# A change to a kernel

A Trainium2 kernel in raw Bass. Each change is traced through the code before it is run; then its result is given, and at the end why.

## The inputs

From the reference program:

~~~python
D_MODEL = 1024
BATCH = 1
SEQ = 1024
DEPTH = 1
D_CONV = D_MODEL // 2
D_ATTN = D_MODEL - D_CONV
D_MIX = D_CONV + D_ATTN
HEAD_DIM = 64
N_HEADS = D_ATTN // HEAD_DIM
CONV_GROUPS = D_CONV // HEAD_DIM
CONV_WIDTH = 3
ROPE_DIM = HEAD_DIM // 4
ROPE_THETA = 500000.0
N_IDX_HEADS = 8
IDX_DIM = 64
TOPK_MAX = 256
Q_BLOCK = 128
EPS = 1e-6
kernel_name = "hybrid_conv_dsa_parallel_heads"
SPLIT_SIZES = [D_CONV, D_CONV, D_CONV, D_CONV,
               D_ATTN, D_ATTN, D_ATTN, D_ATTN,
               N_IDX_HEADS * IDX_DIM, IDX_DIM, N_IDX_HEADS]
D_IN = sum(SPLIT_SIZES)
_drawn_inputs = setup_inputs
def setup_inputs(seed: int = 0) -> dict:
    key = jax.random.key(seed)
    ks = jax.random.split(key, 14)
    f32 = jnp.float32
    x = jax.random.normal(ks[0], (BATCH, SEQ, D_MODEL), f32)
    c = jax.random.normal(ks[1], (BATCH, D_MODEL), f32)
    offsets = jax.random.randint(ks[2], (BATCH, 1), 0, 1024, dtype=jnp.int32)
    positions = (jnp.arange(SEQ, dtype=jnp.int32)[None, :] + offsets).astype(jnp.int32)
    w_ada = jax.random.normal(ks[3], (D_MODEL, 3 * D_MODEL), f32) * (0.5 * D_MODEL ** -0.5)
    b_ada = jax.random.normal(ks[4], (3 * D_MODEL,), f32) * 0.1
    norm_in = 1.0 + 0.05 * jax.random.normal(ks[5], (D_MODEL,), f32)
    w_in = jax.random.normal(ks[6], (D_MODEL, D_IN), f32) * (D_MODEL ** -0.5)
    conv_w = jax.random.normal(ks[7], (CONV_WIDTH, D_CONV), f32) * (CONV_WIDTH ** -0.5)
    conv_b = jax.random.normal(ks[8], (D_CONV,), f32) * 0.02
    gn_conv = 1.0 + 0.05 * jax.random.normal(ks[9], (D_CONV,), f32)
    gn_attn = 1.0 + 0.05 * jax.random.normal(ks[10], (D_ATTN,), f32)
    w_out = jax.random.normal(ks[11], (D_MIX, D_MODEL), f32) * (D_MIX ** -0.5)
    norm_f = 1.0 + 0.05 * jax.random.normal(ks[12], (D_MODEL,), f32)
    return {"x": x, "c": c, "positions": positions, "w_ada": w_ada, "b_ada": b_ada,
            "norm_in": norm_in, "w_in": w_in, "conv_w": conv_w, "conv_b": conv_b,
            "gn_conv": gn_conv, "gn_attn": gn_attn, "w_out": w_out, "norm_f": norm_f}
def setup_inputs(seed=0):
    import zlib
    import numpy as np
    out = dict(_drawn_inputs(seed))
    spreads = {}
    factors = {'conv_b': 8.0, 'gn_conv': 7.071, 'gn_attn': 7.071}
    for name, (base, spread) in spreads.items():
        noise = np.random.default_rng([zlib.crc32(name.encode()), seed]).standard_normal(out[name].shape)
        drawn = base * np.exp(spread * noise) if base else spread * noise
        out[name] = __import__('jax').numpy.asarray(drawn.astype(out[name].dtype))
    for name, factor in factors.items():
        out[name] = (out[name] * factor).astype(out[name].dtype)
    return out
~~~

## The kernel

This version passes the check below. Parts that the changes do not touch are left out, as marked.

~~~python
from contextlib import ExitStack
import numpy as np
import concourse.bass as bass
from concourse import mybir
P = 128
D = 1024
S = 1024
KT = D // P
NB = S // P
HD = 64
NH = 8
NIH = 8
NT = 4
ROPE = 16
TOPK = 256
ROUND = 8
HALF = 512
# ... lines 18 to 33 left out
V_FREQ, V_SIGN, V_EPS, V_COLS = 56, 57, 58, 64
def two_pi_parts():
    left, parts = 2 * np.pi, []
    for _ in range(3):
        m, e = np.frexp(left)
# ... lines 39 to 46 stand in the diff
STARTS = {s: 512 * i for i, s in enumerate(("cb", "cc", "cu", "cz", "aq", "ak", "av", "az", "iq"))}
# ... lines 48 to 57 stand in the diff
        ("cu", 0): [("vt", 3)],
    }
    for t in range(NT):
        n = UNIT[("cz", t)] + 1
        after.setdefault(UNITS[n], []).append(("cn", t))
    out = []
    for n, u in enumerate(UNITS):
        out.append(("unit", n))
# ... lines 66 to 74 stand in the diff
HALVINGS = 10
# ... lines 76 to 84 left out
def build(nc, a):
    with ExitStack() as ctx:
        base = 16512
        used = [0]
        def at(name, shape, dt, kb):
            off = base + int(kb * 1024)
            assert off % 32 == 0
            return nc.alloc_sbuf_tensor_at(name, shape, dt, offset=off)
        def sem(name):
            return ctx.enter_context(nc.semaphore(name))
        arena = ctx.enter_context(nc.sbuf_tensor("arena", [P, 207 * 256], F32))
        hH = at("hH", [P, KT, S], F32R, 0)
        hL = at("hL", [P, KT, S], F32R, 32)
        wo = at("wo", [P, KT, D], F32, 32)
        raw = at("raw", [P, NRAW, KT, P], F32, 64)
        wH = at("wH", [P, 2, KT, P], F32R, 76)
        wL = at("wL", [P, 2, KT, P], F32R, 84)
        bias = at("bias", [P, 36 * P], BF16, 92)
        score = at("score", [P, 33 * P], F32, 93.5)
        identF = at("identF", [P, P], F32, 110)
# ... lines 105 to 112 left out
        lo, step, hi, cand, count, good, need, most = (srch[:, NI * k:NI * k + NI] for k in range(8))
# ... lines 114 to 124 left out
        xin = at("xin", [P, NB, D], F32, 113)
# ... lines 126 to 148 stand in the diff
        convc = at("convc", [P, S], F32, 145)
# ... lines 150 to 168 left out
        delta = at("delta", [16, NB], F32, 188)
# ... lines 170 to 179 stand in the diff
        normf = at("normf", [P, D], F32, 101)
        xe = at("xe", [P, 2, D], F32, 121)
        oe = at("oe", [P, 2, D], F32, 129)
        te = at("te", [P, 2, D], F32, 137)
# ... lines 184 to 194 stand in the diff
        s_ones = sem("s_ones"); s_csilu = sem("s_csilu"); s_sumsq = sem("s_sumsq")
# ... lines 196 to 199 left out
        s_red = sem("s_red"); s_trig = sem("s_trig"); s_tab = sem("s_tab")
        s_raw = [sem(f"s_raw{i}") for i in range(NRAW)]
# ... lines 202 to 210 stand in the diff
        s_range = sem("s_range"); s_halve = sem("s_halve"); s_count = sem("s_count"); s_need = sem("s_need")
# ... lines 212 to 217 left out
        s_stack = [sem(f"s_stack{i}") for i in range(2)]
# ... lines 219 to 226 left out
        s_gacc = sem("s_gacc"); s_gp = sem("s_gp"); s_grow = sem("s_grow"); s_gout = sem("s_gout")
        s_gate = sem("s_gate"); s_nf = sem("s_nf"); s_bg = sem("s_bg")
        s_yH = sem("s_yH"); s_yL = sem("s_yL"); s_op = sem("s_op"); s_og = sem("s_og")
        s_xe = [sem("s_xe0"), sem("s_xe1")]
        s_res = sem("s_res"); s_fsq = sem("s_fsq"); s_fv = sem("s_fv"); s_fs = sem("s_fs")
# ... lines 232 to 239 stand in the diff
        def bias_of(i):
            o = (i * (i + 1) // 2) * P
            return bias[:, o:o + (i + 1) * P]
        def rows(h):
            return slice(HD * (h % 2), HD * (h % 2) + HD)
# ... lines 245 to 251 left out
        SLOTS = []
# ... lines 253 to 260 left out
        SLOT_AT = {u: n for n, u in enumerate(SLOTS)}
        def prob_of(sb, b):
            o = sum(4 * sb + x + 1 for x in range(b)) * P
# ... lines 264 to 274 stand in the diff
            engine.tensor_tensor(hL[:, kt, :], xT[:, kt, :], hH[:, kt, :].bitcast(F32), ALU.subtract).then_inc(done, 1)
        block = ctx.enter_context(nc.Block())
        @block.sync
        def _(sp):
            sp.dma_start(vec[:], a["vecs"]).then_inc(s_const, 16)
            sp.dma_start(identF[:], a["ident_f"]).then_inc(s_const, 16)
            sp.dma_start(pairs[:], a["pairs"]).then_inc(s_const, 16)
            def load(n):
# ... lines 283 to 289 stand in the diff
            for kt in range(KT):
# ... lines 291 to 302 left out
            def load_gate(kt):
                if kt >= 4:
                    sp.wait_ge(s_gacc, kt - 3)
                sp.dma_start(gw[:, kt % 4, :], w_ada[kt, :, 2 * D:3 * D]).then_inc(s_gw[kt % 4], 16)
# ... lines 307 to 394 stand in the diff
                if h == 2:
                    for ct in range(KT):
                        sp.dma_start(wo[:, ct, :], a["w_out"][P * ct:P * ct + P, :]).then_inc(s_wo, 16)
            sp.wait_ge(s_tp, len(CH))
            sp.dma_start(normf[:], a["norm_f"].rearrange("(o n) -> o n", o=1).broadcast_to([P, D])).then_inc(s_nf, 16)
# ... lines 400 to 411 left out
        def _(pe):
            pe.wait_ge(s_const, 16 * 3)
            for kt in range(KT):
# ... lines 415 to 418 left out
                for t in range(NB):
                    mm = pe.transpose(two(2 * (kt % 4))[:, P * t:P * t + P], xin[:, t, P * kt:P * kt + P], identF[:])
                mm.then_inc(s_xtp, 1)
            pe.wait_ge(s_acc, KT)
            pe.wait_ge(s_ones, 1)
            pe.wait_ge(s_xt, KT)
            for j in range(2 * KT):
                mm = pe.matmul(ps[:, 0, j:j + 1], acc[:, P * j:P * j + P], onesF[:], start=(j == 0), stop=True,
# ... lines 427 to 433 stand in the diff
                    pe.wait_ge(s_evac, n - 1)
                if n == 0:
                    pe.wait_ge(s_h, 1)
# ... lines 437 to 444 stand in the diff
                            if kt in HL_POOL:
# ... lines 446 to 454 stand in the diff
                            scored += 1
                mm.then_inc(s_unit, 1)
            def index_scores(i, h):
                n = (i + 1) * P
# ... lines 459 to 475 stand in the diff
                    unit(n)
# ... lines 477 to 483 stand in the diff
                    pe.wait_ge(s_iw, 1)
                    for half in range(2):
                        mm = pe.matmul(ps[0:1, 4 + half, :], onesF[:], gacc[:, HALF * half:HALF * half + HALF], start=True, stop=True)
                    mm.then_inc(s_gp, 1)
                elif kind == "vt":
# ... lines 489 to 493 left out
                    for b in range(NB):
                        mm = pe.transpose(two(4 + 2 * (n % 2))[:, P * b:P * b + P], vst[:, n % 2, P * b:P * b + P], identF[:])
                    mm.then_inc(s_vt, 1)
                elif kind == "cn":
# ... lines 498 to 502 left out
                    for half in range(2):
                        mm = pe.matmul(ps[:, 4 + half, :], pairs[:], conv0[:, HALF * half:HALF * half + HALF], start=True, stop=True)
# ... lines 505 to 619 left out
        def _(act):
            A = nc.scalar.activation
# ... lines 622 to 629 left out
            A(rstd, sumsq, ACT.Sqrt).then_inc(s_std, 1)
            for kt in range(KT):
                act.wait_ge(s_xtp, kt + 1)
                A(xT[:, kt, :], two(2 * (kt % 4)), ACT.Copy).then_inc(s_xt, 1)
            def split_high(n):
# ... lines 635 to 642 stand in the diff
                act.wait_ge(s_h, kt + 1)
                A(hH[:, kt, :], xT[:, kt, :], ACT.Copy).then_inc(s_hH, 1)
            def evacuate(n):
                sec, t = UNITS[n]
# ... lines 647 to 660 stand in the diff
                elif sec == "cc":
# ... lines 662 to 665 left out
                    A(convc[:], src, ACT.Copy).then_inc(s_evac, 1)
                elif sec == "cu":
                    if t == 0:
                        act.wait_ge(s_vt, NT)
# ... lines 670 to 686 stand in the diff
                  scale=vec[:, V_CW + 8 + t:V_CW + 9 + t]).then_inc(s_cvt, 1)
                A(conv1[:], convs[:, 1:1 + S], ACT.Copy, scale=vec[:, V_CW + 4 + t:V_CW + 5 + t]).then_inc(s_cvt, 1)
                act.wait_ge(s_cvy, 2 * t + 1)
                A(conv1[:], convs[:, 0:S], ACT.Copy, scale=vec[:, V_CW + t:V_CW + 1 + t]).then_inc(s_cvt, 1)
# ... lines 691 to 693 left out
            A(tabS[:], ang[:], ACT.Sin).then_inc(s_trig, 1)
            A(turns[:], ang[:], ACT.Abs).then_inc(own_act, 1)
            act.wait_ge(s_red, 2)
            A(tabC[:], turns[:], ACT.Sin).then_inc(s_trig, 1)
# ... lines 698 to 714 stand in the diff
                        act.wait_ge(s_idx, u + 1)
                        if u >= 2:
# ... lines 717 to 724 stand in the diff
                    for g in range(2):
                        A(VV[:, :, 2 * n + g, HD * g:HD * g + HD], src[:, :, g, :], ACT.Copy).then_inc(s_vh, 1)
                    for g in range(2):
                        mm = A(vfull[:, :, 2 * n + g, HD - HD * g:2 * HD - HD * g], src[:, :, g, :], ACT.Copy)
                    mm.then_inc(s_v, 1)
                elif kind == "cn":
                    act.wait_ge(s_cvp, n + 1)
# ... lines 732 to 746 stand in the diff
# ... lines 747 to 749 left out
                A(prob_of(sb, i % 4), two(2 * (u % 2))[:, 0:(i + 1) * P], ACT.Exp, bias=nmx[:, u:u + 1], scale=-1.0,
# ... lines 751 to 824 left out
        def _(dve):
            v = nc.vector
            chain = [0]
            def link(ins):
                chain[0] += 1
                ins.then_inc(own_dve, 1)
                dve.wait_ge(own_dve, chain[0])
# ... lines 832 to 871 left out
            v.tensor_scalar(turns[:], turns[:], -1.0, float(np.pi / 2), ALU.mult, ALU.add).then_inc(s_red, 1)
# ... lines 873 to 884 stand in the diff
            wg = wsgn[:].rearrange("p b h -> p (b h)")
            link(v.tensor_scalar(wg, iwp, 0.0, 2.0, ALU.is_ge, ALU.mult))
            link(v.tensor_scalar(wg, wg, 1.0, None, ALU.subtract))
            v.scalar_tensor_tensor(wf, iwp, IDX_SCALE, wg, ALU.mult, ALU.mult).then_inc(s_iw, 1)
            def gate_sum(kt):
                dve.wait_ge(s_gw[kt % 4], 16 * (kt // 4 + 1))
                if kt == 0:
                    v.tensor_scalar(gacc[:], gw[:, 0, :], csilu[:, 0:1], None, ALU.mult).then_inc(s_gacc, 1)
                else:
# ... lines 894 to 914 stand in the diff
                    u = NIH * (i - 2) + h
# ... lines 916 to 918 left out
                    else:
                        dve.wait_ge(s_score, u)
                        v.scalar_tensor_tensor(score_of(i), relu[:, u % 2, 0:n], wsgn[:, i, h:h + 1], score_of(i),
                                               ALU.mult, ALU.add).then_inc(s_score, 1)
                b = i - IDX_BLOCKS[0]
# ... lines 924 to 929 stand in the diff
                link(v.tensor_scalar(step, step, 0.5, None, ALU.mult))
                link(v.memset(hi, -TAKEN))
                dve.wait_ge(s_caus, NI)
                with dve.Fori(0, HALVINGS):
                    v.tensor_tensor(cand, lo, step, ALU.add).then_inc(s_halve, 1)
# ... lines 935 to 967 left out
            def top_keys(i):
# ... lines 969 to 971 left out
                with dve.Fori(0, dve.value_load(rounds[0:1, b:b + 1], min_val=1, max_val=TOPK // ROUND)):
# ... lines 973 to 981 left out
# ... lines 982 to 988 stand in the diff
# ... lines 989 to 992 left out
            def row_max(u):
                i = u % NB
                dve.wait_ge(s_lg, u + 1)
                src = two(2 * (u % 2))[:, 0:(i + 1) * P]
# ... lines 997 to 1095 left out
        @block.gpsimd
# ... lines 1097 to 1105 stand in the diff
            for kt in HL_POOL:
                low_h(g, pool, kt, s_hLp)
# ... lines 1108 to 1119 stand in the diff
                        pool.wait_ge(s_cvt, 3 * t + 2)
                        g.tensor_tensor(conv0[:], conv0[:], conv1[:], ALU.add).then_inc(s_cvy, 1)
# ... lines 1122 to 1127 left out
                elif kind == "idx":
                    pool.wait_ge(s_score, NIH * (n - 1))
                    pool.wait_ge(s_range, 2 * (n - 1))
# ... lines 1131 to 1138 stand in the diff
                    g.tensor_tensor(convb[:], convb[:], conv1[:], ALU.mult).then_inc(own_pool, 1)
# ... lines 1140 to 1154 left out
                if kind == "vt":
                    for e in range(2):
                        pool.wait_ge(s_vh, 2 * n + e + 1)
                        pool.wait_ge(s_v, n + 1)
                        o = HD - HD * e
# ... lines 1160 to 1168 stand in the diff
                    z = ya[:, t, HALF * half:HALF * half + HALF]
                    if t:
                        pool.wait_ge(s_yn, t)
                    mm = g.tensor_tensor(ysq[half][:], z, z, ALU.mult)
                mm.then_inc(s_ysq, 1)
            def pair_scale(t):
                for half in range(2):
                    z = ya[:, t, HALF * half:HALF * half + HALF]
                    pool.wait_ge(s_yrs, 2 * t + half + 1)
                    mm = g.tensor_tensor(z, z, ysq[half][:], ALU.mult)
# ... lines 1179 to 1192 left out
INPUTS = ("x", "positions", "w_ada", "w_out", "norm_f", "b_gate", "w_ik", "w_units", "vecs", "ident_f",
          "pairs", "sel", "delta")
def kernel(x, c, positions, w_ada, b_ada, norm_in, w_in, conv_w, conv_b, gn_conv, gn_attn, w_out, norm_f):
    import concourse.bacc as bacc
    from concourse.bass_utils import run_bass_kernel_spmd
# ... lines 1198 to 1204 stand in the diff
    for at, v in ((V_C, c), (V_NORM, norm_in), (V_BSH, b_ada[:D]), (V_BSC, b_ada[D:2 * D]), (V_CW, conv_w),
                  (V_CB, conv_b), (V_GC, gn_conv), (V_GA, gn_attn)):
# ... lines 1207 to 1218 stand in the diff
        "sel": np.where(np.arange(16)[:, None] // NB == np.arange(P)[None, :] // HD, HD * EPS, 0.0).astype(np.float32),
        "delta": (np.arange(16)[:, None] % NB == np.arange(NB)[None, :]).astype(np.float32),
# ... lines 1221 to 1223 left out
    aps = {k: nc.dram_tensor("in_" + k, arrays["in_" + k].shape, mybir.dt.from_np(arrays["in_" + k].dtype),
                             kind="ExternalInput").ap() for k in INPUTS}
# ... lines 1226 to 1228 left out
~~~

## The check

Each version is built for the chip and then run in the instruction-level simulator with its race detector on. The run must end, and the outputs must be finite and agree with the reference within bounds. A version can fail by a data race, a semaphore race, a deadlock, NaN or inf, wrong values, a read of memory that it has not written, or a refusal by the build. The simulator fills memory that was never written with NaN and refuses most reads of bytes that still belong to an earlier tile.

## Change 1, to the kernel above

~~~diff
--- before.py
+++ after.py
@@ -39,8 +39,8 @@
         parts.append(float(np.round(m * 256) / 256 * 2.0 ** e))
         left -= parts[-1]
     return parts + [float(left)]
-UNITS = ([("ik", 0)] + [("aq", t) for t in range(NT)] + [("iq", t) for t in range(NT)]
-         + [("ak", t) for t in range(NT)] + [("av", t) for t in range(NT)]
+UNITS = ([("ik", 0)] + [("iq", t) for t in range(NT)] + [("aq", 0), ("ak", 0)]
+         + [("aq", t) for t in range(1, NT)] + [("ak", t) for t in range(1, NT)] + [("av", t) for t in range(NT)]
          + [(s, t) for t in range(NT) for s in ("cc", "cu", "cb", "cz")] + [("az", t) for t in range(NT)])
 NU = len(UNITS)
 UNIT = {u: n for n, u in enumerate(UNITS)}
@@ -48,10 +48,11 @@
 NRAW = 2
 def schedule():
     after = {
-        ("aq", 0): [("iwt", 0)],
-        ("aq", 3): [("gate", 0)],
-        ("ak", 2): [("idx", 2), ("idx", 3)],
-        ("ak", 3): [("idx", 4), ("idx", 5), ("idx", 6), ("idx", 7)],
+        ("iq", 0): [("iwt", 0)],
+        ("iq", 3): [("gate", 0)],
+        ("aq", 0): [("idx", 2), ("idx", 3)],
+        ("ak", 0): [("idx", 4), ("idx", 5)],
+        ("aq", 1): [("idx", 6), ("idx", 7)],
         ("av", 2): [("vt", 0)],
         ("av", 3): [("vt", 1)],
         ("cc", 0): [("vt", 2)],
@@ -66,9 +67,27 @@
         out += after.get(u, [])
     return out
 SCHEDULE = schedule()
-EARLY = UNIT[("av", 0)]
-SPLITS = {("unit", UNIT[("iq", 1)]): "aq", ("unit", UNIT[("ak", 1)]): "iq", ("unit", UNIT[("cc", 0)]): "ak"}
-SCORES_IN = {UNIT[("ak", 3)]: (2, 8), UNIT[("av", 0)]: (4, 0), UNIT[("av", 1)]: (6, 0)}
+TURNED = [u for u in UNITS if u[0] in ("iq", "aq", "ak")]
+TURN_AT = {u: m for m, u in enumerate(TURNED)}
+NR = HD - ROPE
+IQ0 = TOPK
+HIGHS = {}
+for _u in TURNED:
+    HIGHS.setdefault(UNITS[UNIT[_u] + 1] if _u[1] == 0 else _u, []).append(TURN_AT[_u])
+SPILLS = {}
+for _u in TURNED:
+    SPILLS.setdefault(UNIT[_u] + (3 if _u[1] == 0 else 2), []).append(TURN_AT[_u])
+def pieces(t):
+    out, j = [], P * (t - 1)
+    while j < P * t:
+        h, d = divmod(j, NR)
+        n = min(NR - d, P * t - j)
+        out.append((h, ROPE + d, j - P * (t - 1), n))
+        j += n
+    return out
+def spilled(m):
+    return 16 * sum(4 if TURNED[x][1] == 0 else 2 * len(pieces(TURNED[x][1])) for x in range(m % 2, m + 1, 2))
+SCORES_IN = {UNIT[("ak", 0)]: (2, 4), UNIT[("aq", 1)]: (4, 0), UNIT[("aq", 2)]: (6, 0)}
 HL_POOL = (2, 5)
 IDX_BLOCKS = range(TOPK // P, NB)
 NI = len(IDX_BLOCKS)
@@ -126,23 +145,23 @@
         xT = at("xT", [P, KT, S], F32, 145)
         wa = [at(f"wa{i}", [P, 2 * D], F32, kb) for i, kb in enumerate((177, 185, 93, 101))]
         acc = at("acc", [P, 2 * D], F32, 193)
-        iqs = at("iqs", [P, NIH, S], F32R, 113)
+        iqs = at("iqs", [P, NIH, S - IQ0], F32R, 113)
         iks1 = at("iks1", [P, S], F32R, 145)
         iks2 = at("iks2", [P, S], F32R, 149)
-        Taqk = at("Taqk", [P, NT, S], F32, 153)
-        Tiq = at("Tiq", [P, NT, S], F32, 93.5)
-        T = {"iq": Tiq, "aq": Taqk, "ak": Taqk}
-        cx = at("cx", [P, S], F32, 169)
-        cs = at("cs", [P, S], F32, 173)
+        T = [at(f"T{i}", [P, S], F32, kb) for i, kb in enumerate((153, 157))]
+        swap = at("swap", [P, S], F32, 161)
+        Tik = at("Tik", [P, S], F32, 165)
+        kiH = at("kiH", [P, S], F32R, 137)
+        kiL = at("kiL", [P, S], F32R, 141)
         tabC = at("tabC", [P, S], F32, 177)
         tabS = at("tabS", [P, S], F32, 181)
-        Tik = at("Tik", [P, S], F32, 185)
         hlH = [at(f"hlH{i}", [P, S], F32R, kb) for i, kb in enumerate((189, 72))]
         hlL = [at(f"hlL{i}", [P, S], F32R, kb) for i, kb in enumerate((193, 185))]
         relu = at("relu", [P, 2, S], F32, 197)
         posi = at("posi", [P, S], I32, 169)
         ang = at("ang", [P, S], F32, 173)
         turns = at("turns", [P, S], F32, 189)
+        swapk = at("swapk", [P, S], F32, 197)
         VV = at("VV", [P, NB, NH, 2 * HD], F32R, 113)
         vfull = at("vfull", [P, NB, NH, 2 * HD], F32, 113)
         vst = at("vst", [P, 2, S], F32, 145)
@@ -170,10 +189,10 @@
         dT = at("dT", [16, P], F32, 188.25)
         ya = at("ya", [P, NT, S], F32, 64)
         ysq = [at(f"ysq{i}", [P, HALF], F32, kb) for i, kb in enumerate((186, 205))]
-        gw = at("gw", [P, 4, D], F32, 113)
-        gacc = at("gacc", [P, D], F32, 129)
-        bgate = at("bgate", [1, D], F32, 133)
-        grow = at("grow", [1, D], F32, 137)
+        gw = at("gw", [P, 4, D], F32, 93.5)
+        gacc = at("gacc", [P, D], F32, 201)
+        bgate = at("bgate", [1, D], F32, 169)
+        grow = at("grow", [1, D], F32, 173)
         gate = at("gate", [P, D], F32, 106)
         yH = [at(f"yH{i}", [P, KT, P], F32R, kb) for i, kb in enumerate((145, 153, 161, 113))]
         yL = [at(f"yL{i}", [P, KT, P], F32R, kb) for i, kb in enumerate((149, 157, 165, 117))]
@@ -184,11 +203,9 @@
         ps = ctx.enter_context(nc.psum_tensor("ps", [P, 8, HALF], F32))
         def two(b):
             return ps[:, b:b + 2, :].rearrange("p b n -> p (b n)")
-        dx = nc.dram_tensor("rope_x", [3, NH, ROPE, S], F32).ap()
-        dp = nc.dram_tensor("rope_partner", [3, NH, ROPE, S], F32).ap()
-        dr = nc.dram_tensor("rope_rotated", [3, NH, ROPE, S], F32).ap()
+        diq = nc.dram_tensor("turned_iq", [2, NIH, ROPE, S - IQ0], F32).ap()
         dgate = nc.dram_tensor("gate_row", [D], F32).ap()
-        dqk = nc.dram_tensor("qk_halves", [2, 2, NT, P, S], F32).ap()
+        dqk = nc.dram_tensor("qk_halves", [2, 2, NH, HD, S], F32).ap()
         s_const = sem("s_const"); s_pos = sem("s_pos")
         s_x = [sem(f"s_x{t}") for t in range(NB)]
         s_wa = [sem(f"s_wa{i}") for i in range(4)]
@@ -202,9 +219,9 @@
         s_wH = sem("s_wH"); s_wL = sem("s_wL")
         s_unit = sem("s_unit"); s_evac = sem("s_evac")
         s_iwt = sem("s_iwt"); s_iw = sem("s_iw")
-        s_cx = sem("s_cx"); s_rot = sem("s_rot"); s_back = sem("s_back"); s_bounce = sem("s_bounce")
+        s_rot = sem("s_rot"); s_iqr = sem("s_iqr")
         s_kiH = sem("s_kiH"); s_kiL = sem("s_kiL"); s_kidup = sem("s_kidup")
-        s_splH = sem("s_splH"); s_splL = sem("s_splL")
+        s_splH = sem("s_splH"); s_splL = sem("s_splL"); s_splP = sem("s_splP")
         s_spill = [sem("s_spill0"), sem("s_spill1")]
         s_idx = sem("s_idx"); s_relu = sem("s_relu"); s_score = sem("s_score")
         s_caus = sem("s_caus"); s_round = sem("s_round"); s_mask = sem("s_mask")
@@ -232,8 +249,6 @@
         s_fin = sem("s_fin")
         s_out = [sem("s_out0"), sem("s_out1")]
         own_act = sem("own_act"); own_dve = sem("own_dve"); own_pool = sem("own_pool")
-        SECT = {"aq": 0, "iq": 1, "ak": 2}
-        NBOUNCE = 6
         def score_of(i):
             o = (i * (i + 1) // 2 - 3) * P
             return score[:, o:o + (i + 1) * P]
@@ -264,11 +279,17 @@
             return prob[sb][:, o:o + (4 * sb + b + 1) * P]
         def slot_bank(u):
             return 4 + SLOT_AT[u] % 2
-        def section_low(engine, waits, sec, t):
-            m = NT * SECT[sec] + t
+        def cols_of(m):
+            return slice(IQ0, S) if TURNED[m][0] == "iq" else slice(0, S)
+        def turned_low(engine, waits, m, done):
             waits.wait_ge(s_splH, m + 1)
-            engine.tensor_tensor(hlL[m % 2][:], T[sec][:, t, :], hlH[m % 2][:].bitcast(F32),
-                                 ALU.subtract).then_inc(s_splL, 1)
+            c = cols_of(m)
+            engine.tensor_tensor(hlL[m % 2][:, c], T[m % 2][:, c], hlH[m % 2][:, c].bitcast(F32), ALU.subtract).then_inc(done, 1)
+        def wait_low(waits, m):
+            if m < NT:
+                waits.wait_ge(s_splL, m + 1)
+            else:
+                waits.wait_ge(s_splP, m + 1 - NT)
         def low_h(engine, waits, kt, done):
             waits.wait_ge(s_h, kt + 1)
             waits.wait_ge(s_hH, kt + 1)
@@ -283,7 +304,7 @@
                 if NRAW <= n < NU + NRAW:
                     sp.wait_ge(s_wL, n - NRAW + 1)
                 if n == 0:
-                    sp.dma_start(raw[:, 0, :, 0:72], a["w_ik"]).then_inc(s_raw[0], 16)
+                    sp.dma_start(raw[:, 0, :, :], a["w_ik"]).then_inc(s_raw[0], 16)
                 else:
                     sp.dma_start(raw[:, n % NRAW, :, :], a["w_units"][n - 1]).then_inc(s_raw[n % NRAW], 16)
             w_ada = a["w_ada"].rearrange("(k p) n -> k p n", p=P)
@@ -307,88 +328,68 @@
             sp.wait_ge(s_xt, KT)
             for kt in range(4):
                 load_gate(kt)
-            sp.dma_start(bgate[:], a["b_gate"].rearrange("(o n) -> o n", o=1)).then_inc(s_bg, 16)
-            def rope_out(sec):
-                sp.wait_ge(s_evac, UNIT[(sec, NT - 1)] + 1)
-                k = SECT[sec]
-                for odd in range(2):
-                    b = HD * odd
-                    for (lo, n, dst, to) in ((0, 16, dx, 0), (0, 8, dp, 8), (8, 8, dp, 0)):
-                        sp.dma_start(dst[k, odd::2, to:to + n, :].rearrange("t r s -> r t s"),
-                                     T[sec][b + lo:b + lo + n, :, :]).then_inc(s_bounce, 16)
-                sp.wait_ge(s_bounce, 16 * NBOUNCE * (k + 1) + 32 * k)
-                sp.wait_ge(s_back, 16 if k == 0 else 16 + 32 * k)
-                sp.dma_start(cx[:], dx[k].rearrange("h r s -> (h r) s")).then_inc(s_cx, 16)
-                sp.dma_start(cs[:], dp[k].rearrange("h r s -> (h r) s")).then_inc(s_cx, 16)
-            def rope_back(sec):
-                k = SECT[sec]
-                sp.wait_ge(s_rot, k + 2)
-                sp.dma_start(dr[k].rearrange("h r s -> (h r) s"), cx[:]).then_inc(s_bounce, 32)
-                sp.wait_ge(s_bounce, (16 * NBOUNCE + 32) * (k + 1))
-                for odd in range(2):
-                    sp.dma_start(T[sec][HD * odd:HD * odd + ROPE, :, :],
-                                 dr[k, odd::2, :, :].rearrange("t r s -> r t s")).then_inc(s_back, 16)
-            def spill(sec):
-                for t in range(NT):
-                    m = NT * SECT[sec] + t
-                    sp.wait_ge(s_splH, m + 1)
-                    sp.wait_ge(s_splL, m + 1)
-                    for half, src in enumerate((hlH[m % 2], hlL[m % 2])):
-                        if sec == "iq":
-                            for odd in range(2):
-                                sp.dma_start(iqs[HD * half:HD * half + HD, 2 * t + odd, :].bitcast(F32),
-                                             src[HD * odd:HD * odd + HD, :].bitcast(F32)).then_inc(s_spill[m % 2], 16)
-                        else:
-                            sp.dma_start(dqk[("aq", "ak").index(sec), half, t], src[:].bitcast(F32)).then_inc(s_spill[m % 2], 32)
+            def spill(m):
+                sec, t = TURNED[m]
+                sp.wait_ge(s_splH, m + 1)
+                wait_low(sp, m)
+                for half, src in enumerate((hlH[m % 2][:].bitcast(F32), hlL[m % 2][:].bitcast(F32))):
+                    if t == 0:
+                        for g in range(2):
+                            rows = src[HD * g:HD * g + HD, cols_of(m)]
+                            if sec == "iq":
+                                dst = diq[half, :, 8 * g:8 * g + 8, :]
+                            else:
+                                dst = dqk[("aq", "ak").index(sec), half, :, 8 * g:8 * g + 8, :]
+                            sp.dma_start(dst, rows).then_inc(s_spill[m % 2], 16)
+                    else:
+                        for h, d, row, k in pieces(t):
+                            rows = src[row:row + k, cols_of(m)]
+                            if sec == "iq":
+                                dst = iqs[HD * half + d:HD * half + d + k, h, :].bitcast(F32)
+                            else:
+                                dst = dqk[("aq", "ak").index(sec), half, h, d:d + k, :]
+                            sp.dma_start(dst, rows).then_inc(s_spill[m % 2], 16)
             for kind, n in SCHEDULE:
                 if kind != "unit":
                     continue
                 if 1 <= n < NU - NRAW:
                     load(n + NRAW)
-                if UNITS[n] == ("aq", 0):
-                    sp.wait_ge(s_evac, 1)
-                    sp.wait_ge(s_tab, 1)
-                    sp.dma_start(cx[0:16, :], Tik[0:16, :]).then_inc(s_cx, 16)
-                    sp.dma_start(cs[0:8, :], Tik[8:16, :]).then_inc(s_cx, 16)
-                    sp.dma_start(cs[8:16, :], Tik[0:8, :]).then_inc(s_cx, 16)
-                    sp.wait_ge(s_rot, 1)
-                    sp.dma_start(Tik[0:16, :], cx[0:16, :]).then_inc(s_back, 16)
-                if UNITS[n] == ("aq", 1):
+                if UNITS[n] == ("iq", 0):
+                    sp.dma_start(bgate[:], a["b_gate"].rearrange("(o n) -> o n", o=1)).then_inc(s_bg, 16)
+                if UNITS[n] == ("iq", 1):
+                    for src, dst, ready in ((kiH, iks1, s_kiH), (kiL, iks2, s_kiL)):
+                        sp.wait_ge(ready, 1)
+                        for o in (0, HD):
+                            sp.dma_start(dst[o:o + 8, :].bitcast(F32), src[0:8, :].bitcast(F32)).then_inc(s_kidup, 16)
+                            sp.dma_start(dst[o + 8:o + HD, :].bitcast(F32), src[HD:HD + 56, :].bitcast(F32)).then_inc(s_kidup, 16)
+                if UNITS[n] == ("iq", 2):
                     for kt in range(4, KT):
                         load_gate(kt)
-                if UNITS[n] == ("iq", 0):
+                for m in SPILLS.get(n, ()):
+                    spill(m)
+                if UNITS[n] == ("aq", 0):
+                    sp.wait_ge(s_spill[0], spilled(0))
+                    for half in range(2):
+                        sp.dma_start(iqs[HD * half:HD * half + ROPE, :, :].bitcast(F32),
+                                     diq[half].rearrange("h r s -> r h s")).then_inc(s_iqr, 16)
+                if UNITS[n] == ("aq", 1):
                     sp.wait_ge(s_grow, 1)
                     sp.dma_start(dgate.rearrange("(o n) -> o n", o=1), grow[:]).then_inc(s_gout, 16)
-                if UNITS[n] == ("aq", 2):
-                    sp.wait_ge(s_kiH, 1)
-                    sp.dma_start(iks1[HD:P, :].bitcast(F32), iks1[0:HD, :].bitcast(F32)).then_inc(s_kidup, 16)
-                    sp.wait_ge(s_kiL, 1)
-                    sp.dma_start(iks2[HD:P, :].bitcast(F32), iks2[0:HD, :].bitcast(F32)).then_inc(s_kidup, 16)
-                sec, t = UNITS[n]
-                if sec in SECT and t == NT - 1:
-                    rope_out(sec)
-                if UNITS[n] in (("iq", 0), ("ak", 0), ("av", 2)):
-                    rope_back({"iq": "aq", "ak": "iq", "av": "ak"}[sec])
-                if UNITS[n] == ("ak", 2):
-                    sp.wait_ge(s_gout, 16)
-                if UNITS[n] in (("iq", 2), ("ak", 2), ("cu", 0)):
-                    spill({"iq": "aq", "ak": "iq", "cu": "ak"}[sec])
             sp.wait_ge(s_cvn, NT)
             sp.wait_ge(s_mask, NI)
             sp.dma_start(gate[:], dgate.rearrange("(o n) -> o n", o=1).broadcast_to([P, D])).then_inc(s_gate, 16)
             for i in range(2):
-                sp.wait_ge(s_spill[i], 16 * (4 * 2 + 4 * 4))
+                sp.wait_ge(s_spill[i], spilled(len(TURNED) - 2 + i))
             for h in range(NH):
                 if h == 2:
                     sp.wait_ge(s_unit, NU)
                 if h >= 2:
                     sp.wait_ge(s_lg, NB * (h - 1))
-                t, r = h // 2, rows(h)
                 for i, dst in enumerate((qs, ks1, ks2)):
                     for half in range(2):
                         part = half if i == 0 else i - 1
                         sp.dma_start(dst[h % 2][HD * half:HD * half + HD, :].bitcast(F32),
-                                     dqk[min(i, 1), part, t, r, :]).then_inc(s_stack[h % 2], 16)
+                                     dqk[min(i, 1), part, h, :, :]).then_inc(s_stack[h % 2], 16)
                 if h == 0:
                     sp.dma_start(sel[:], a["sel"]).then_inc(s_delta, 16)
                     sp.dma_start(delta[:], a["delta"]).then_inc(s_delta, 16)
@@ -427,7 +428,7 @@
                                skip_group_check=True)
             mm.then_inc(s_modp, 1)
             def unit(n):
-                m = 72 if n == 0 else P
+                w = (S - IQ0) // 2 if UNITS[n][0] == "iq" else HALF
                 pe.wait_ge(s_wH, n + 1)
                 pe.wait_ge(s_wL, n + 1)
                 if n >= 2:
@@ -437,8 +438,8 @@
                 b, first = SCORES_IN.get(n, (0, 0))
                 scored = 0
                 for half in range(2):
-                    out = ps[0:m, 2 * (n % 2) + half, :]
-                    cols = slice(HALF * half, HALF * half + HALF)
+                    out = ps[:, 2 * (n % 2) + half, 0:w]
+                    cols = slice(S - w * (2 - half), S - w * (1 - half))
                     for kt in range(KT):
                         if n == 0 and half == 0:
                             pe.wait_ge(s_hH, kt + 1)
@@ -446,9 +447,9 @@
                                 pe.wait_ge(s_hLp, HL_POOL.index(kt) + 1)
                             else:
                                 pe.wait_ge(s_hL, kt + 1 - sum(k < kt for k in HL_POOL))
-                        pe.matmul(out, wH[:, n % 2, kt, 0:m], hH[:, kt, cols], start=(kt == 0), stop=False)
-                        pe.matmul(out, wH[:, n % 2, kt, 0:m], hL[:, kt, cols], start=False, stop=False)
-                        mm = pe.matmul(out, wL[:, n % 2, kt, 0:m], hH[:, kt, cols], start=False, stop=(kt == KT - 1))
+                        pe.matmul(out, wH[:, n % 2, kt, :], hH[:, kt, cols], start=(kt == 0), stop=False)
+                        pe.matmul(out, wH[:, n % 2, kt, :], hL[:, kt, cols], start=False, stop=False)
+                        mm = pe.matmul(out, wL[:, n % 2, kt, :], hH[:, kt, cols], start=False, stop=(kt == KT - 1))
                         at_step = KT * half + kt + 1
                         while b and at_step > first and scored * (2 * KT - first) < 2 * NIH * (at_step - first):
                             index_scores(b + scored // NIH, scored % NIH)
@@ -459,17 +460,19 @@
                 u = NIH * (i - 2) + h
                 if u == 0:
                     pe.wait_ge(s_grow, 1)
-                    pe.wait_ge(s_kidup, 32)
-                    pe.wait_ge(s_spill[0], 64 * 4)
-                    pe.wait_ge(s_spill[1], 64 * 4)
+                    pe.wait_ge(s_kidup, 16 * 8)
+                    pe.wait_ge(s_iqr, 32)
+                    pe.wait_ge(s_spill[0], spilled(2))
+                    pe.wait_ge(s_spill[1], spilled(3))
                     pe.wait_ge(s_iw, 1)
                 if u >= 2:
                     pe.wait_ge(s_relu, u - 1)
                 dst = two(4 + 2 * (u % 2))
                 for o in range(0, n, HALF):
                     e = min(n, o + HALF)
-                    pe.matmul(dst[:, o:e], iqs[:, h, P * i:P * i + P], iks1[:, o:e], start=True, stop=False)
-                    mm = pe.matmul(dst[:, o:e], iqs[:, h, P * i:P * i + P], iks2[:, o:e], start=False, stop=True)
+                    q = iqs[:, h, P * i - IQ0:P * i - IQ0 + P]
+                    pe.matmul(dst[:, o:e], q, iks1[:, o:e], start=True, stop=False)
+                    mm = pe.matmul(dst[:, o:e], q, iks2[:, o:e], start=False, stop=True)
                 mm.then_inc(s_idx, 1)
             for kind, n in SCHEDULE:
                 if kind == "unit":
@@ -477,7 +480,7 @@
                 elif kind == "iwt":
                     pe.wait_ge(s_evac, 1)
                     for b in range(NB):
-                        mm = pe.transpose(ps[:, 4, NIH * b:NIH * b + NIH], Tik[64:72, P * b:P * b + P], identF[64:72, 64:72])
+                        mm = pe.transpose(ps[:, 4, NIH * b:NIH * b + NIH], Tik[32:40, P * b:P * b + P], identF[32:40, 32:40])
                     mm.then_inc(s_iwt, 1)
                 elif kind == "gate":
                     pe.wait_ge(s_gacc, KT)
@@ -635,8 +638,7 @@
                 act.wait_ge(s_raw[n % NRAW], 16 * (n // NRAW + 1))
                 if n >= 2:
                     act.wait_ge(s_unit, n - 1)
-                m = 72 if n == 0 else P
-                A(wH[:, n % 2, :, 0:m], raw[:, n % NRAW, :, 0:m], ACT.Copy).then_inc(s_wH, 1)
+                A(wH[:, n % 2, :, :], raw[:, n % NRAW, :, :], ACT.Copy).then_inc(s_wH, 1)
             split_high(0)
             split_high(1)
             for kt in range(KT):
@@ -647,14 +649,31 @@
                 act.wait_ge(s_unit, n + 1)
                 src = two(2 * (n % 2))
                 if sec == "ik":
-                    A(Tik[0:72, :], src[0:72, :], ACT.Copy).then_inc(s_evac, 1)
-                elif sec in SECT:
-                    if sec == "ak" and t == 0:
-                        act.wait_ge(s_splL, NT)
-                    A(T[sec][:, t, :], src, ACT.Copy).then_inc(s_evac, 1)
+                    A(Tik[:], src, ACT.Copy)
+                    A(swapk[0:HD, :], src[HD:P, :], ACT.Copy)
+                    A(swapk[HD:P, :], src[0:HD, :], ACT.Copy).then_inc(s_evac, 1)
+                elif UNITS[n] in TURN_AT:
+                    m = TURN_AT[UNITS[n]]
+                    if m >= 2:
+                        wait_low(act, m - 2)
+                    out, halves = T[m % 2][:, cols_of(m)], src
+                    if sec == "iq":
+                        out = out.rearrange("p (b n) -> p b n", b=2)
+                        halves = ps[:, 2 * (n % 2):2 * (n % 2) + 2, 0:(S - IQ0) // 2]
+                    mm = A(out, halves, ACT.Copy)
+                    if t == 0:
+                        if sec != "iq":
+                            act.wait_ge(s_rot, 2 if sec == "aq" else 3)
+                        for g in range(2):
+                            out = swap[HD * g:HD * g + HD, cols_of(m)]
+                            if sec == "iq":
+                                out = out.rearrange("p (b n) -> p b n", b=2)
+                            mm = A(out, halves[HD - HD * g:P - HD * g], ACT.Copy)
+                    mm.then_inc(s_evac, 1)
                 elif sec == "av":
                     if t == 0:
                         act.wait_ge(s_idx, NIH * len(IDX_BLOCKS))
+                        act.wait_ge(s_gout, 16)
                     if t >= 2:
                         act.wait_ge(s_vt, t - 1)
                     A(vst[:, t % 2, :], src, ACT.Copy).then_inc(s_evac, 1)
@@ -670,17 +689,24 @@
                     A(convu[:], src, ACT.Copy).then_inc(s_evac, 1)
                 elif sec == "cb":
                     if t == 0:
-                        act.wait_ge(s_splL, 3 * NT)
+                        wait_low(act, len(TURNED) - 1)
                     else:
                         act.wait_ge(s_cvn, t)
                     A(convb[:], src, ACT.Copy).then_inc(s_evac, 1)
                 elif sec == "cz":
                     if t == 0:
-                        act.wait_ge(s_spill[0], 16 * 24)
-                        act.wait_ge(s_spill[1], 16 * 24)
+                        for i in range(2):
+                            act.wait_ge(s_spill[i], spilled(len(TURNED) - 2 + i))
                     A(yconv[:, t, :], src, ACT.Silu).then_inc(s_evac, 1)
                 elif sec == "az":
                     A(azs[:, t, :], src, ACT.Silu).then_inc(s_evac, 1)
+            def turned_high(m):
+                if TURNED[m][1] == 0:
+                    act.wait_ge(s_rot, 2 + ("iq", "aq", "ak").index(TURNED[m][0]))
+                if m >= 2:
+                    act.wait_ge(s_spill[m % 2], spilled(m - 2))
+                c = cols_of(m)
+                A(hlH[m % 2][:, c], T[m % 2][:, c], ACT.Copy).then_inc(s_splH, 1)
             def taps(t):
                 act.wait_ge(s_cvs, t + 1)
                 A(conv0[:], convs[:, 2:2 + S], ACT.Identity, bias=vec[:, V_CB + t:V_CB + t + 1],
@@ -698,17 +724,19 @@
             for kind, n in SCHEDULE[1:]:
                 if kind == "unit":
                     evacuate(n)
-                    if n + 2 < NU and n != EARLY:
+                    if n + 2 < NU:
                         split_high(n + 2)
+                    if UNITS[n] == ("iq", 0):
+                        act.wait_ge(s_rot, 1)
+                        A(kiH[:], Tik[:], ACT.Copy).then_inc(s_kiH, 1)
+                    for m in HIGHS.get(UNITS[n], ()):
+                        turned_high(m)
                     sec, t = UNITS[n]
                     if sec == "cb":
                         taps(t)
                     if sec == "cz":
                         act.wait_ge(s_cvy, 2 * t + 2)
                         A(conv0[:], convb[:], ACT.Square).then_inc(s_cvq, 1)
-                    if UNITS[n] == ("aq", 1):
-                        act.wait_ge(s_back, 16)
-                        A(iks1[0:HD, :], Tik[0:HD, :], ACT.Copy).then_inc(s_kiH, 1)
                 elif kind == "idx":
                     for h in range(NIH):
                         u = NIH * (n - 2) + h
@@ -717,8 +745,6 @@
                             act.wait_ge(s_score, u - 1)
                         w = (n + 1) * P
                         A(relu[:, u % 2, 0:w], two(4 + 2 * (u % 2))[:, 0:w], ACT.Relu, scale=wabs[:, n, h:h + 1]).then_inc(s_relu, 1)
-                    if n == 5:
-                        split_high(EARLY + 2)
                 elif kind == "vt":
                     act.wait_ge(s_vt, n + 1)
                     src = two(4 + 2 * (n % 2)).rearrange("p (b g d) -> p b g d", b=NB, g=2)
@@ -732,15 +758,6 @@
                     A(conv1[:], two(4), ACT.Ln, scale=1.0 / HD, bias=vec[:, V_EPS:V_EPS + 1]).then_inc(s_cvd, 1)
                     act.wait_ge(s_cvd, n + 1)
                     A(conv1[:], conv1[:], ACT.Exp, scale=-0.5).then_inc(s_cvr, 1)
-                if (kind, n) in SPLITS:
-                    sec = SPLITS[(kind, n)]
-                    for t in range(NT):
-                        m = NT * SECT[sec] + t
-                        if t == 0:
-                            act.wait_ge(s_back, 16 + 32 * (SECT[sec] + 1))
-                        if m >= 2:
-                            act.wait_ge(s_spill[m % 2], 64 * (m // 2))
-                        A(hlH[m % 2][:], T[sec][:, t, :], ACT.Copy).then_inc(s_splH, 1)
             def weights(u):
                 h, i = u // NB, u % NB
                 sb = i // 4
@@ -873,12 +890,18 @@
             dve.wait_ge(s_trig, 2)
             v.tensor_scalar(tabS[:], tabS[:], vec[:, V_SIGN:V_SIGN + 1], None, ALU.mult).then_inc(s_tab, 1)
             dve.wait_ge(s_tab, 1)
-            def rotate(k, n, count):
-                dve.wait_ge(s_cx, count)
-                v.tensor_tensor(cx[0:n, :], cx[0:n, :], tabC[0:n, :], ALU.mult)
-                link(v.tensor_tensor(cs[0:n, :], cs[0:n, :], tabS[0:n, :], ALU.mult))
-                v.tensor_tensor(cx[0:n, :], cx[0:n, :], cs[0:n, :], ALU.add).then_inc(s_rot, 1)
-            rotate(0, ROPE, 48)
+            def rotate(m):
+                sec = TURNED[m][0]
+                c = cols_of(m)
+                dve.wait_ge(s_evac, UNIT[TURNED[m]] + 1)
+                v.tensor_tensor(T[m % 2][:, c], T[m % 2][:, c], tabC[:, c], ALU.mult)
+                link(v.tensor_tensor(swap[:, c], swap[:, c], tabS[:, c], ALU.mult))
+                v.tensor_tensor(T[m % 2][:, c], T[m % 2][:, c], swap[:, c], ALU.add).then_inc(s_rot, 1)
+            dve.wait_ge(s_evac, 1)
+            v.tensor_tensor(turns[0:72, :], Tik[0:72, :], tabC[0:72, :], ALU.mult)
+            link(v.tensor_tensor(swapk[0:72, :], swapk[0:72, :], tabS[0:72, :], ALU.mult))
+            v.tensor_tensor(Tik[0:8, :], turns[0:8, :], swapk[0:8, :], ALU.add)
+            v.tensor_tensor(Tik[HD:HD + 8, :], turns[HD:HD + 8, :], swapk[HD:HD + 8, :], ALU.add).then_inc(s_rot, 1)
             dve.wait_ge(s_iwt, 1)
             iwp = ps[:, 4, 0:NB * NIH]
             wf = wabs[:].rearrange("p b h -> p (b h)")
@@ -894,21 +917,22 @@
                     dve.wait_ge(s_gacc, kt)
                     v.scalar_tensor_tensor(gacc[:], gw[:, kt % 4, :], csilu[:, kt:kt + 1], gacc[:], ALU.mult, ALU.add).then_inc(s_gacc, 1)
             dve.wait_ge(s_kiH, 1)
-            v.tensor_tensor(iks2[0:HD, :], Tik[0:HD, :], iks1[0:HD, :].bitcast(F32), ALU.subtract).then_inc(s_kiL, 1)
-            for kt in range(KT):
+            v.tensor_tensor(kiL[:], Tik[:], kiH[:].bitcast(F32), ALU.subtract).then_inc(s_kiL, 1)
+            rotate(TURN_AT[("iq", 0)])
+            turned_low(v, dve, 0, s_splL)
+            for kt in range(4):
                 gate_sum(kt)
+            turned_low(v, dve, 1, s_splL)
+            for kt in range(4, KT):
+                gate_sum(kt)
+            turned_low(v, dve, 2, s_splL)
+            turned_low(v, dve, 3, s_splL)
             dve.wait_ge(s_gp, 1)
             dve.wait_ge(s_bg, 16)
             v.tensor_tensor(grow[:], ps[0:1, 4:6, :].rearrange("p b n -> p (b n)"), bgate[:], ALU.add).then_inc(s_grow, 1)
-            rotate(1, P, 48 + 32)
-            dve.wait_ge(s_kiL, 1)
-            for t in range(NT):
-                section_low(v, dve, "aq", t)
-            rotate(2, P, 48 + 64)
-            for t in range(NT):
-                section_low(v, dve, "iq", t)
+            rotate(TURN_AT[("aq", 0)])
             dve.wait_ge(s_iw, 1)
-            dve.wait_ge(s_splL, 2 * NT)
+            dve.wait_ge(s_splL, NT)
             for i in IDX_BLOCKS:
                 n = (i + 1) * P
                 for h in range(NIH):
@@ -924,6 +948,8 @@
                 dve.wait_ge(s_score, NIH * (b + 1))
                 v.tensor_reduce(lo[:, b:b + 1], score_of(i), mybir.AxisListType.X, ALU.min).then_inc(s_range, 1)
                 v.tensor_reduce(step[:, b:b + 1], score_of(i), mybir.AxisListType.X, ALU.max).then_inc(s_range, 1)
+                if i == 3:
+                    rotate(TURN_AT[("ak", 0)])
             def find_threshold():
                 dve.wait_ge(s_range, 2 * NI)
                 link(v.tensor_tensor(step, step, lo, ALU.subtract))
@@ -982,7 +1008,6 @@
                     dve.wait_ge(s_round, 6)
                     dve.sem_clear(s_round)
                 v.tensor_scalar(bias_of(i), sc, TAKEN, -BIG, ALU.not_equal, ALU.mult).then_inc(s_mask, 1)
-            rotate(3, P, 48 + 96)
             dve.wait_ge(s_ones, 1 + ROUND)
             find_threshold()
             take_above()
@@ -1097,9 +1122,8 @@
         def _(pool):
             g = nc.gpsimd
             def split_low(n):
-                m = 72 if n == 0 else P
                 pool.wait_ge(s_wH, n + 1)
-                g.tensor_tensor(wL[:, n % 2, :, 0:m], raw[:, n % NRAW, :, 0:m], wH[:, n % 2, :, 0:m].bitcast(F32),
+                g.tensor_tensor(wL[:, n % 2, :, :], raw[:, n % NRAW, :, :], wH[:, n % 2, :, :].bitcast(F32),
                                 ALU.subtract).then_inc(s_wL, 1)
             split_low(0)
             split_low(1)
@@ -1108,12 +1132,15 @@
             for kind, n in SCHEDULE:
                 if kind == "unit":
                     sec, t = UNITS[n]
-                    if sec != "cb" and n + 2 < NU and n != EARLY:
+                    if sec != "cb" and n + 2 < NU:
                         split_low(n + 2)
+                    for m in HIGHS.get(UNITS[n], ()):
+                        if m >= NT:
+                            turned_low(g, pool, m, s_splP)
                     if sec == "cb":
                         pool.wait_ge(s_evac, UNIT[("cu", t)] + 1)
                         if t == 0:
-                            pool.wait_ge(s_splL, 3 * NT)
+                            wait_low(pool, len(TURNED) - 1)
                             g.memset(convs[:, 0:2], 0.0).then_inc(s_pad, 1)
                         g.tensor_tensor(convs[:, 2:2 + S], convc[:], convu[:], ALU.mult).then_inc(s_cvs, 1)
                         split_low(n + 2)
@@ -1131,8 +1158,6 @@
                     d = score_of(n)[:, P * n:P * n + P]
                     g.affine_select(out=d, in_=d, compare_op=ALU.is_ge, fill=FUTURE, base=0, pattern=[[-1, P]],
                                     channel_multiplier=1).then_inc(s_caus, 1)
-                    if n == 5:
-                        split_low(EARLY + 2)
                 elif kind == "cn":
                     pool.wait_ge(s_cvr, n + 1)
                     pool.wait_ge(s_cvy, 2 * n + 2)
@@ -1160,9 +1185,6 @@
                         mm = g.tensor_tensor(VV[:, :, 2 * n + e, o:o + HD], vfull[:, :, 2 * n + e, o:o + HD],
                                              VV[:, :, 2 * n + e, HD - o:2 * HD - o].bitcast(F32), ALU.subtract)
                     mm.then_inc(s_vv, 1)
-                if SPLITS.get((kind, n)) == "ak":
-                    for t in range(NT):
-                        section_low(g, pool, SPLITS[(kind, n)], t)
             def pair_square(t):
                 pool.wait_ge(s_o, 4 * (t + 1))
                 for half in range(2):
@@ -1198,7 +1220,16 @@
     def columns(v):
         return np.asarray(v).reshape(-1, P).T
     w_in = np.asarray(w_in)
-    tiles = np.stack([w_in[:, STARTS[s] + P * t:STARTS[s] + P * t + P] for s, t in UNITS[1:]])
+    head = np.arange(NH)[:, None] * HD
+    first = np.concatenate([(head + r + np.arange(8)).reshape(-1) for r in (0, 8)])
+    rest = (head + ROPE + np.arange(NR)).reshape(-1)
+    turned = np.concatenate([first, rest])
+    plain = np.arange(NH * HD)
+    tiles = np.stack([w_in[:, STARTS[s] + (turned if (s, t) in TURN_AT else plain)[P * t:P * t + P]] for s, t in UNITS[1:]])
+    w_ik = np.zeros((D, P), np.float32)
+    w_ik[:, 0:8] = w_in[:, 4608:4616]
+    w_ik[:, HD:HD + 56] = w_in[:, 4616:4672]
+    w_ik[:, 32:40] = w_in[:, 4672:4680]
     freq = np.float32(500000.0) ** (-np.arange(ROPE // 2, dtype=np.float32) / np.float32(ROPE // 2))
     row = np.arange(P) % ROPE
     vecs = np.zeros((P, V_COLS), np.float32)
@@ -1207,12 +1238,12 @@
         v = columns(v)
         vecs[:, at:at + v.shape[1]] = v
     vecs[:, V_FREQ] = freq[row % (ROPE // 2)]
-    vecs[:, V_SIGN] = np.where(row < ROPE // 2, -1.0, 1.0)
+    vecs[:, V_SIGN] = np.where(np.arange(P) < HD, -1.0, 1.0)
     vecs[:, V_EPS] = EPS
     group = np.arange(P) // HD
     arrays = {
         "x": x, "positions": positions, "w_ada": w_ada, "w_out": w_out, "norm_f": norm_f, "b_gate": b_ada[2 * D:],
-        "w_ik": w_in[:, 4608:4680].reshape(KT, P, 72).transpose(1, 0, 2),
+        "w_ik": w_ik.reshape(KT, P, P).transpose(1, 0, 2),
         "w_units": tiles.reshape(NU - 1, KT, P, P).transpose(0, 2, 1, 3),
         "vecs": vecs, "ident_f": np.eye(P, dtype=np.float32),
         "pairs": (group[:, None] == group[None, :]).astype(np.float32),
~~~

### Trace

1. Hunks in order.
- `UNITS`, `schedule`: ik=0, iq=1..4, aq0=5, ak0=6, aq1..3=7..9, ak1..3=10..12, av=13..16; iwt after 1, gate after 4, idx after 5, 6, 7.
- `TURNED` (m=0..11 is unit m+1), `HIGHS`, `SPILLS`, `pieces`, `spilled`, `SCORES_IN`.
- SBUF: `iqs` 113-137 KiB, `T` 153/157, `swap` 161, `Tik` 165, `kiH` 137, `kiL` 141, `swapk` 197, `gw` 93.5, `gacc` 201, `bgate` 169, `grow` 173.
- DRAM `diq`, `dqk` per head; new `s_iqr`, `s_splP`; `s_cx`, `s_back`, `s_bounce` go.
- `cols_of`, `turned_low`, `wait_low`.
- Sync: full `w_ik` load, new `spill`, key copies on `s_kidup`; rope bounces and `sp.wait_ge(s_gout, 16)` go.
- PE: iq units 384 columns a half; new waits at u=0; transpose of `Tik[32:40]`.
- ACT: evacuation with swaps, `turned_high`, `kiH`, `s_gout` wait at av0.
- DVE: `rotate` in place, key rotation, lows 0..3 around the gate sums.
- Pool: lows 4..11.
- Host: permuted columns, `w_ik` layout, `V_SIGN`.

2. Tables. `HIGHS`: unit 2 has m=0,1; unit 3 m=2; unit 4 m=3; unit 6 m=4; unit 7 m=5,6; units 8..12 m=7..11. `SPILLS`: n=4 has m=0,1; n=5 m=2; 6 m=3; 8 m=4; 9 m=5,6; 10..14 m=7..11. `pieces(1)` has 3 pieces, `pieces(2)` 4 (16, 48, 48, 16), `pieces(3)` 3. DMAs per m: 4, 6, 8, 6, 4, 4, 6, 8, 6, 6, 8, 6. So spilled(0)=64, (1)=96, (2)=192, (3)=192. `s_kidup`: 8 DMAs, 128, matches `16 * 8`. `s_iqr`: 2 DMAs, 32.

3. Can `s_spill[0] >= 64` be met by a later spill? Spill 2 waits `s_splH >= 3`, and `turned_high(2)` waits `s_spill[0] >= spilled(0)` first. Every same-parity pair is chained this way, so each threshold has one meaning.

4. Does `T[m % 2]` get overwritten early? `evacuate` waits `wait_low(act, m - 2)`; the low waits `s_splH >= m + 1`, behind the high, behind the rotation. The tight case is unit 7 (m=6), which needs `s_splP >= 1`: high 4 is issued at unit 6, and Pool runs low 4 at unit 6. Unit 8 needs low 5, from unit 7's highs. `hlL[m % 2]` is rewritten only after high m, which waited for spill m-2. Closed.

5. `swap`: written at iq0, aq0 (after `s_rot >= 2`), ak0 (after `s_rot >= 3`). `s_rot` order on DVE: key 1, iq0 2, aq0 3, ak0 4, matching `2 + index` in `turned_high`. Reads and rewrites alternate correctly.

6. Deadlock around the gate? DVE: key rotation, `s_iwt` (PE needs only `s_evac >= 1`), `s_kiH` (ACT at unit 1), rotate iq0, low 0 (ACT at unit 2). Sync at n=2 waits `s_kiH`, `s_kiL`; at n=3 `load(5)` needs `s_wL >= 4` (ACT `split_high(3)` precedes `kiH`), then `load_gate(4..7)` needs `s_gacc` 1..4, which follow low 0. At n=4 `load(6)` needs `split_high(4)` from unit 2; spills 0, 1 follow. High 2 needs spill 0, high 3 spill 1; both arrive. PE gate needs `s_gacc >= 8`, `s_iw`. No cycle.

7. Deadlock around the scores? PE unit 6 reaches u=0 after step 4 and needs spill 2 (n=5) and spill 3 (n=6). Sync n=5: `load(7)` needs `split_high(5)` (unit 3). Sync n=6: `load(8)` needs `split_high(6)` (unit 4, before high 3). `s_grow` follows low 3 on DVE. ACT evacuates unit 5, then relu u=0..15; DVE rotates aq0 and scores; rotate ak0 waits `s_evac >= 7`, which ACT gives right after idx 3. Scores per unit: `scored * 12 < 16 * (at_step - 4)` ends at 16; 48 in all. Pool's idx waits come behind DVE work that is free. ACT at unit 7 waits `s_rot >= 4` and spill 3; `split_high(9)` needs `load(9)` at n=7, behind `s_wL >= 8`. All reachable.

8. PSUM banks 4-5: transposes, then gate (waits `s_iw`), then scores (wait `s_grow`). For iq units the evacuation reads only `0:384` of each bank, as written. Closed.

9. Aliases with earlier tensors. `gw` 93.5-109.5 lies over `wa2`, `wa3`, loaded after `s_xt >= KT` and an unprinted stretch of sync code; whether that stretch waits for the last reads of `wa` is left out. `score` reuses those bytes after `s_idx`, behind `s_grow`, behind all gate sums. `gacc` 201-205 is the second half of `relu`: relu follows `s_idx`, behind the gate matmul. Which earlier tensors stand at 201 is left out.

10. `swapk` at 197 over `acc` (193-201) and `relu[:, 0]`: written after unit 0, which follows PE's reads of `acc`; read before `s_rot` 1. `Tik`, `T`, `swap` over `xT`: unit 0 waited for every `hH`, `hL`. `kiH`, `kiL`, `iqs` over `xin`: transposes long done.

11. `bgate` at 169 over `posi` and `xT[:, 6]`. The DMA now stands at n=1, after `load(3)`, which waits `s_wL >= 2` only; that follows `split_high(1)`, issued before the `hH` loop. So does anything order this DMA after the readers of `xT[:, 6, :]` (145+24 = 169 KiB)? The printed waits before it are `s_xt >= KT` (xT written) and `s_wL`. `load(2)` is not in the loop (n starts at 1 and loads 3), so it is issued earlier with `s_wL >= 1`. For n >= 2 `split_high` waits `s_unit`, but `load(3)` waits `s_wL >= 3 - 2 + 1 = 2`, that is `split_low(1)`, before `low_h` on Pool. `NRAW` prints as 2. Neither wait implies `s_h`, `s_hH` or `s_hL`.

12. Following step 11: `xT[:, 6, :]` is scaled (`s_h`), read by ACT into `hH[:, 6]` and by `low_h` into `hL[:, 6]`. The DMA writes partition 0, bytes 169-173 KiB, of that slice. `posi` also sits at 169 and is loaded by DMA on `s_pos`; that load must wait for the `xT` readers, and in sync order it lies in lines 291-302 (before `s_xt >= KT`) or on another queue; those lines are left out. ACT computes the Sin tables before evacuating unit 1, and `posi` over live `xT` needs such a wait. If it stands in sync code before the loop, `xT` is safe, but then the `bgate` DMA follows the `posi` load with no printed wait on DVE's read of `posi`. The old code had `s_evac >= 1` and `s_tab >= 1` before writing `cx` at this same address; both waits went with the removed block. In either placement the printed lines leave the `bgate` write unordered against a reader or writer of those bytes. The Trainium skill, "DMA: Bandwidth & Descriptors", states that sharing a queue does not order two DMAs; only the completion semaphore does.

13. `grow` at 173 over `ang`: written by DVE after `s_tab`, later protected by `s_gout` at av0. `turns` at 189 over `hlH[0]`: read before `s_rot` 1, high 0 waits `s_rot >= 2`. Closed.

14. Values. Rows 0-63 of tile 0 hold dims 0-7 per head, rows 64-127 dims 8-15; frequency is row % 8; sign -1 below 64. Key dims 8-15 sit at rows 64-71, the rest at 72-119. Layouts agree. DVE inputs share start partitions; ACT's shifted copies start at 0 or 64.

15. Weighing. Counts, deadlock and values close. The open fault is the `bgate` DMA at 169 KiB, issued at n=1 with the `s_tab` wait gone, against `xT[:, 6]` and `posi`. An unprinted wait in `load` or the sync preamble could close it. Forecast: a data race on that write, early in the run.

Verdict before the run: it fails with a data race (chance of passing: 30 in 100).

### Result

The version failed with a data race.

~~~text
RaceCondition: Single-core race (core 0)
WRITE(bgate_129) without proper synchronization with prior op WRITE(posi_91) that updates s_pos to 16, but this WRITE only waited on s_pos >= 0. Both are SDMA packets (numbered per (queue, engine) ring, over the whole run, in the order their producers registered them): prior is packets on HWDGE queue of SP (qSPDynamicHW) engines 0,1,2,3,4,5,6,7,8,9,10,11,12,13,14,15 (#22 on engine 0); current is packets on HWDGE queue of SP (qSPDynamicHW) engines 0 (#28 on engine 0): same ring (engine 0), but no packet from #22 up to (not including) #28 carries DMB or WB, and a bit on the later packet itself o [cut]
Prior Instruction I-176 :  SP DMACopy wait:S[s_hLp]>=2 out=[dt.int32@posi_91_set:[[1024, 128], [1, 1024]]] in=[dt.int32@in_positions_set:[[0, 128], [1, 1024]]] queue=qSPDynamicHW mode=Copy oob_is_err=True cce_op=AluOpType.bypass single_packet=False ant_dge_precooked=True  update:S[s_pos]+=16
Current Instruction I-184 :  SP DMACopy out=[dt.float32@bgate_129_set:[[1024, 1], [1, 1024]]] in=[dt.float32@in_b_gate_set:[[1024, 1], [1, 1024]]] queue=qSPDynamicHW mode=Copy oob_is_err=True cce_op=AluOpType.bypass single_packet=False ant_dge_precooked=True  update:S[s_bg]+=16
~~~

## Trying a fix

Step 12 found it: I-184 writes `bgate` over `posi`, loaded by I-176 (`s_pos` to 16), having waited on `s_pos >= 0`. The message is cut. Restoring `s_tab >= 1` there orders the write after both the load and, unlike waiting on `s_pos`, DVE's read.

~~~diff
--- before.py
+++ after.py
@@ -356,4 +356,5 @@
                     load(n + NRAW)
                 if UNITS[n] == ("iq", 0):
+                    sp.wait_ge(s_tab, 1)
                     sp.dma_start(bgate[:], a["b_gate"].rearrange("(o n) -> o n", o=1)).then_inc(s_bg, 16)
                 if UNITS[n] == ("iq", 1):
~~~

`s_tab` follows the position load and the angle work on DVE, so the write comes after both. The old code waited on `s_tab` at the same unit, n=1, and the sine tables need no later sync DMA, so no deadlock is expected. The remaining risk is a second fault: the earlier users of `gacc` at 201 KiB are not printed, and the reordered spills, scores and rotations have not yet been run to the end. Chance of passing: 72 in 100.

The patched version failed with a data race.

~~~text
RaceCondition: Single-core race (core 0)
READ(T1_79) without proper synchronization with prior op WRITE(T1_79) which is Activation instruction #41, but this READ is only synchronized with Activation instructions through #40.
Prior Instruction I-4285 : ACT Activation wait:S[s_unit]>=3 out=[dt.float32@T1_79_set+256:[[1024, 128], [1, 768]]] in=[dt.float32@ps_set:[[4096, 128], [512, 2], [1, 384]], 0, 1, 0] func=ActivationFunctionType.Copy  update:S[s_evac]++1
Current Instruction I-4291 : ACT Activation out=[dt.float32r@hlH1_87_set+256:[[1024, 128], [1, 768]]] in=[dt.float32@T1_79_set+256:[[1024, 128], [1, 768]], 0, 1, 0] func=ActivationFunctionType.Copy  update:S[s_splH]++1
~~~

### A second try, on top of the first

The first race is gone; the run now gets past `bgate` to another fault that it hid. I-4285 is the ACT evacuation of unit 2, m=1: it waits `s_unit>=3`, writes `T1` in columns 256 to 1023 and raises `s_evac`. I-4291, `turned_high(1)`, reads those bytes on the same engine, synchronized only through Activation instruction #40, while the write is #41. The change set this off: `turned_high` waits on `s_rot` only for t=0, since tiles with t above 0 are not rotated, and m=1 has no `s_spill` wait. For m=2 and up that wait concerns spill m-2, not this evacuation. Queue order does not complete the write, so every tile with t above 0 needs its own evacuation's count: `s_evac >= UNIT[TURNED[m]] + 1`. The t=0 tiles and `kiH` get theirs through `s_rot`.

~~~diff
--- before.py
+++ after.py
@@ -705,4 +705,6 @@
                 if TURNED[m][1] == 0:
                     act.wait_ge(s_rot, 2 + ("iq", "aq", "ak").index(TURNED[m][0]))
+                else:
+                    act.wait_ge(s_evac, UNIT[TURNED[m]] + 1)
                 if m >= 2:
                     act.wait_ge(s_spill[m % 2], spilled(m - 2))
~~~

Each unit raises `s_evac` once, so n + 1 counts the evacuation that wrote this tile; for m=1 that is 3. ACT issues that evacuation before `turned_high(m)` in every entry of `HIGHS`, so the added wait cannot deadlock, and it covers all nine tiles with t above 0. DVE and Pool readers come behind `s_splH`, hence behind the same wait. What remains is a fault later in the run, among unprinted attention or convolution lines that share these bytes. Chance of passing: 75 in 100.

The patched version passed the check.

The pass bears out both waits; the patched version was not run on a chip. The second run tested the `s_tab` wait alone, the last run both. Together they cure the two faults. That `s_tab` follows the `posi` load and DVE's read of it rests on left-out lines, though stated as fact. The `s_tab` wait holds back the `bgate` load and also every later DMA of the sync queue, from `load(4)` on. Only m=1 was reported; the other eight tiles rest on the code.

## Why change 1 failed

Two DMA writes in one ring are not ordered by their place in the queue. The Trainium skill, "DMA: Bandwidth & Descriptors", states that a later descriptor may finish its write before an earlier one and that the completion semaphore gives the order. Before the change `bgate` stood at 133 KiB, and `cx` at 169 was first written after `s_evac >= 1` and `s_tab >= 1`.

The second rule concerns one compute engine: issue order alone does not make an earlier activation's write complete before a later activation reads it, so a wait or an explicit drain has to carry the order. Before the change the splits first waited on `s_back`, which followed the evacuations through the rope DMAs.

A chip could be harmed too (not run): partition 0 of `posi` may hold `b_gate` bits when read, or a late `posi` write may replace `bgate`.

The trace in hindsight. The forecast was right. Steps 11 and 12 decided it, and step 12 named the reported pair with the queue rule. Step 12 placed the `posi` load "in lines 291-302 (before `s_xt >= KT`) or on another queue", and the first placement holds: I-176 is on the SP queue before I-184, and the printed sync code from `sp.wait_ge(s_xt, KT)` on holds no `posi` load. The five packets between #22 and #28 match the four `load_gate` DMAs and `load(3)`.

The `xT[:, 6]` suspicion of step 11 is not the reported pair. The printed wait of I-176, `s_hLp >= 2`, follows Pool's tiles 2 and 5 and does not by itself cover tile 6. The kernel before the change passed with `posi` on the same bytes, so left-out waits before the `posi` load likely shield it, and the `bgate` DMA is issued behind them. The doubt of step 15 is settled: no unprinted wait orders the DMA after `s_pos`. It allowed for one in `load`, but `load` is printed in full. Step 9 rested on left-out lines.

Step 4 checked only overwrites of `T[m % 2]` and placed every high "behind the rotation", which holds for t = 0 alone. Step 15 named one open fault. Both missed that `turned_high(m)` for t > 0 read `T[m % 2]` with no wait on its own unit's `s_evac`. The second run showed that race for m=1, and the patched version closes it. The counts 64, 96, 192, 192, 128, 32 and 48 recount correctly.

To carry over. When a change moves a buffer that a DMA loads onto bytes that an earlier tensor uses, check that the issuing queue waits on a semaphore that follows the earlier tensor's DMA and its last reader; a shared DMA queue does not order two writes, nor a DMA write after a compute engine's read. When a change drops a wait between two instructions of one engine, check that a later one that reads the earlier one's output is still ordered after that write by a wait or an explicit drain.
